# A change to a kernel

A Trainium2 kernel in raw Bass. Each change is traced through the code before it is run; then its result is given, and at the end why.

## The inputs

From the reference program:

~~~python
D_MODEL = 1024
BATCH = 1
SEQ = 256
DEPTH = 2
HEAD_DIM = 64
ROPE_DIM = HEAD_DIM // 4
ROPE_THETA = 500000.0
NORM_EPS = 1e-6
Q_BLOCK = 128
A_HEADS = D_MODEL // 128
A_WIDTH = A_HEADS * HEAD_DIM
A_PATTERNS = ((128, 1), (512, 4), (2048, 16))
B_WIDTH = D_MODEL - A_WIDTH
B_GROUP = 16
B_GROUPS = B_WIDTH // B_GROUP
B_STATE = 64
DT_MIN = 1e-3
DT_MAX = 1e-1
C_HEADS = D_MODEL // HEAD_DIM
C_NOPE = HEAD_DIM - ROPE_DIM
C_VDIM = HEAD_DIM
C_LATENT = D_MODEL // 4
IDX_HEADS = 8
IDX_DIM = 64
TOPK_MAX = 256
C_SPLITS = (C_HEADS * ROPE_DIM, C_HEADS * C_NOPE, C_LATENT, ROPE_DIM, IDX_HEADS * IDX_DIM, IDX_DIM)
C_IN = sum(C_SPLITS) + IDX_HEADS
FF_DENSE = ((8 * D_MODEL // 3 + 127) // 128) * 128
N_EXPERTS = 8
TOP_K_EXPERTS = 2
FF_EXPERT = 7 * D_MODEL // 2
kernel_name = 'hybrid_dilated_s5_dsa_moe_adaln'
~~~

The reference program's inputs, by name, type and shape:

~~~text
x: float32 [1, 256, 1024]
c: float32 [1, 1024]
w_ada: float32 [2, 1024, 6144]
b_ada: float32 [2, 6144]
g_mix: float32 [2, 1024]
g_ffn: float32 [2, 1024]
g_final: float32 [1024]
e_w_in: float32 [1, 1024, 2048]
e_w_out: float32 [1, 1024, 1024]
s5_a_re: float32 [1, 32, 64]
s5_a_im: float32 [1, 32, 64]
s5_log_dt: float32 [1, 32]
s5_b_re: float32 [1, 32, 64, 16]
s5_b_im: float32 [1, 32, 64, 16]
s5_c_re: float32 [1, 32, 16, 64]
s5_c_im: float32 [1, 32, 16, 64]
s5_d: float32 [1, 32, 16]
s5_w_glu: float32 [1, 512, 512]
s5_b_glu: float32 [1, 512]
ff_w_gate: float32 [1, 1024, 2816]
ff_w_up: float32 [1, 1024, 2816]
ff_w_down: float32 [1, 2816, 1024]
o_w_in: float32 [1, 1024, 1880]
o_w_out: float32 [1, 1024, 1024]
mla_g_kv: float32 [1, 256]
mla_w_uk: float32 [1, 256, 16, 48]
mla_w_uv: float32 [1, 256, 16, 64]
moe_w_router: float32 [1, 1024, 8]
moe_b_router: float32 [1, 8]
moe_w_gate: float32 [1, 8, 1024, 3584]
moe_w_up: float32 [1, 8, 1024, 3584]
moe_w_down: float32 [1, 8, 3584, 1024]
~~~

## The kernel

This version passes the check below. Parts that the changes do not touch are left out, as marked.

~~~python
import numpy as np
from contextlib import ExitStack
import concourse.bass as bass
from concourse import mybir
F32 = mybir.dt.float32
F32R = mybir.dt.float32r
U32 = mybir.dt.uint32
I32 = mybir.dt.int32
ALU = mybir.AluOpType
ACT = mybir.ActivationFunctionType
AX = mybir.AxisListType
P = 128
D = 1024
S = 256
NT = S // P
KD = D // P
# ... lines 17 to 30 left out
FF = 2816
FW = 512
FB = (FF + FW - 1) // FW
FL = FF - (FB - 1) * FW
# ... lines 35 to 40 left out
NCI = 4
NS0, NS1 = 5, 7
BROWS = 2 * 6 * KD
# ... lines 44 to 53 left out
C_ID, C_ONE, C_TRI = 0, P, 2 * P
# ... lines 55 to 96 left out
        self.eng, self.sem, self.n = eng, sem, 0
# ... lines 98 to 114 left out
def trunk(nc, A, out):
    ctx = ExitStack()
    with ctx:
        def sb(name, shape, dt=F32):
            return ctx.enter_context(nc.sbuf_tensor(name, shape, dt))
        def sem(name):
            return ctx.enter_context(nc.semaphore(name))
# ... lines 122 to 125 left out
        c_col = sb("c_col", [P, KD])
        g_col = sb("g_col", [P, 4, KD])
        bias_rows = sb("bias_rows", [P, P])
        mod_a = sb("mod_a", [P, 2, KD])
        mod_b = sb("mod_b", [P, 2, KD])
# ... lines 131 to 139 left out
        AT_UT, AT_ADA, AT_WIDE, AT_WORK = 0, KD * S, KD * S + 6 * D, KD * S + 6 * D + 2 * SLOT
# ... lines 141 to 145 left out
        ada = at("ada", AT_ADA, [P, 6 * D])
# ... lines 147 to 151 left out
        ps = [ctx.enter_context(nc.psum_tensor(f"ps{i}", [P, 512], F32)) for i in range(8)]
        ident = cst[:, C_ID:C_ID + P]
        ones = cst[:, C_ONE:C_ONE + P]
# ... lines 155 to 205 left out
        WI = Region(ada[:, 2 * 4 * S:2 * 4 * S + 2048], 2048)
# ... lines 207 to 235 left out
        f_ready = sem("f_ready")
        late_in = sem("late_in")
        fill = [sem(f"slot{i}_filled") for i in range(NS1)]
# ... lines 239 to 244 stand in the diff
        mod_summed = sem("mod_summed")
        mod_ready = sem("mod_ready")
        gate_ready = sem("gate_ready")
# ... lines 248 to 305 left out
        q_i = W1.take(NT, IH, HD)
        k_iw = W1.take(NT, 2 * HD + IH)
        selneg = W1.take(KW)
# ... lines 309 to 315 stand in the diff
        kT1 = WA1.take(8, S)
        v1 = WA1.take(NT, D)
        WX = Region(ada, 2 * 8 * S, 8 * S)
# ... lines 319 to 322 left out
        mid = W2.take(NT, FW)
# ... lines 324 to 348 left out
        rt = bias_rows[:, 0:NT * 48].rearrange("p (t i) -> p t i", t=NT)
        possel = W3.take(NT, E + 1)
        comb = W3.take(NT, E + 1)
        jobs = W3.take(3 * E)
        final_y = hn
        w_ada = A["w_ada"]
# ... lines 355 to 361 stand in the diff
        def push(slot, pieces, user):
            before = last[slot]
            fills[slot] += 16 * len(pieces)
            chunks = users["split"]
            users[user] += NCI if user == "split" else 1
            last[slot] = (user, users[user])
# ... lines 368 to 372 left out
        def item(srcs, k, n, user):
            s = n_item[0] % NS0
            n_item[0] += 1
# ... lines 376 to 384 stand in the diff
        HALVES = [(sec, half) for sec in (0, 1, 3, 4, 2, 5) for half in range(2)]
        for sec, half in HALVES[:4]:
            ada_item(0, sec, half)
        n_first = len(stream) + 1
        e_in = {i: e_in_item(i) for i in (3, 0, 1, 2)}
        glu_w = item(A["s5_w_glu"][0], 4, 512, "weights")
        for sec, half in HALVES[4:]:
            ada_item(0, sec, half)
        e_out = [item(A["e_w_out"][0, :, i * 512:(i + 1) * 512], KD, 512, "weights") for i in range(2)]
        def ff_pieces(kind, b, slot, n=FW):
            if kind in ("gate", "up"):
                return [(block_ap(slot, KD, n), kp(A["ff_w_" + kind][0])[:, :, bass.ds(b * FW, n)])]
            return [(block_ap(slot, n // P, D), kp(A["ff_w_down"][0, bass.ds(b * FW, n), :]))]
        FFK = ("gate", "down", "up")
        ff_slot = {k: (n_item[0] + j) % NS0 for k, j in (("gate", 0), ("up", 1), ("down", 3))}
        n_item[0] += 2
# ... lines 401 to 415 stand in the diff
        ff_last1 = {k: last[ff_slot[k]] for k in FFK}
        ff_chunks1 = users["split"]
        ff_chunk = {k: NCI * j for j, k in enumerate(FFK)}
        CB = 3 * NCI
        for k in FFK:
            fills[ff_slot[k]] += 16 * (FB - 1)
        users["split"] += CB * (FB - 1)
        for k in FFK:
            last[ff_slot[k]] = ("split", users["split"] - CB + ff_chunk[k] + NCI)
        stream.clear()
        ff_last = ff_static(("down",), FB - 1, FL)
        NQI, NCK, NQ0, NQ1 = IH * HD, LAT + ROPE + HD + IH, 256 + 2 * NOPE, 7 * NOPE
        o_w_in = kp(A["o_w_in"][0])
        def o_item(n, *cols):
# ... lines 430 to 435 left out
            return (n, push(s, pieces, "split"))
# ... lines 437 to 439 left out
        s = n_item[0] % NS0
        n_item[0] += 1
        uk_ap = slot_ap(s)[:, 0:2 * 768].rearrange("p (k n) -> p k n", k=2)
# ... lines 443 to 449 stand in the diff
        moe_last0 = list(last)
        moe_order = [(n_item[0] + j) % NS0 for j in range(NS0)]
        moe_c0 = users["split"]
        moe_fill0 = list(fills)
        moe_items = [("gate", 0), ("up", 0)]
        for b in range(1, MB):
            moe_items += [("gate", b), ("up", b), ("down", b - 1)]
        moe_items += [("down", MB - 1)]
# ... lines 458 to 461 left out
        moe_at = {it: i for i, it in enumerate(moe_items)}
        def ff_chunk_of(n):
            return lambda slot, c: (slot_ap(slot)[:, 2 * c * n:(2 * c + 2) * n], P)
        def ff_half_chunk(slot, c):
# ... lines 466 to 472 stand in the diff
        s5_dt = sem("s5_dt")
        s5_x = sem("s5_x")
        s5_mag = sem("s5_mag")
# ... lines 476 to 516 left out
        def _(sp):
            def load(entry):
                slot, pieces, before = entry
                if before is not None:
                    sp.wait_ge(used[before[0]], before[1])
                for dst, src in pieces:
                    sp.dma_start(dst, src).then_inc(fill[slot], 16)
            def small(name, src):
                at_, n = rows_at[name]
                sp.dma_start(vec_rows[at_:at_ + n, :], src.rearrange("o (k p) -> (o k) p", p=P)).then_inc(rows_in, 16)
# ... lines 527 to 530 left out
            sp.dma_start(bias_rows[0:BROWS, :], A["b_ada"].rearrange("l (k p) -> (l k) p", p=P)).then_inc(bias_in, 16)
            for e in static_before[:n_first]:
                load(e)
            sp.dma_start(cst[:, P:C_COS], A["consts"][:, P:C_COS]).then_inc(tables_in, 16)
            for e in static_before[n_first:]:
                load(e)
            def ff_load(k, b, n=FW):
                pieces = ff_pieces("down", b - 1, ff_slot[k]) if k == "down" else ff_pieces(k, b, ff_slot[k], n)
                for dst, src in pieces:
                    sp.dma_start(dst, src).then_inc(fill[ff_slot[k]], 16)
# ... lines 541 to 555 stand in the diff
                kind, b = moe_items[m]
                s = m % NS1
                if kind == "down":
                    src = A["moe_w_down"][0, bass.ds(e, 1), b * 512:(b + 1) * 512, :]
                    sp.dma_start(block_ap(s, 4, D), src.rearrange("e (k p) n -> p (e k) n", p=P)).then_inc(fill[s], 16)
                else:
                    src = A["moe_w_" + kind][0, bass.ds(e, 1), :, b * 512:(b + 1) * 512]
                    sp.dma_start(block_ap(s, KD, 512), src.rearrange("e (k p) n -> p (e k) n", p=P)).then_inc(fill[s], 16)
            for m in moe_order:
                sp.wait_ge(used[moe_last0[m][0]], moe_last0[m][1])
                moe_load(m, 0)
            sp.wait_ge(router_done, 1)
            for m in range(NS0, NS1):
                moe_load(m, 0)
            def moe_wait(m, e):
                sp.wait_ge(lo_ready, e * CE + (moe_c0 + NCI * (m - NS1 + 1)))
            with sp.Fori(0, E - 1) as e:
# ... lines 573 to 581 left out
            sp.wait_ge(tables_ready, 1)
            with sp.If(sp.value_load(job_tab[0:1, 2 * E:2 * E + 1], min_val=0, max_val=E) > 0):
                with sp.Fori(0, E) as e:
                    n_e = sp.value_load(job_tab[0:1, bass.ds(e, 1)], min_val=0, max_val=S)
                    with sp.If(n_e > OVER):
                        job = sp.value_load(job_tab[0:1, bass.ds(e + E, 1)], min_val=E, max_val=2 * E)
# ... lines 588 to 590 left out
            for t in range(NT):
                sp.wait_ge(y_final, t + 1)
                sp.dma_start(out_tok[:, t, :], final_y[:, t, :]).then_inc(out_stored, 16)
            sp.wait_ge(out_stored, 16 * NT)
        @block.gpsimd
        def _(pool):
# ... lines 597 to 601 left out
            def add(o, a, b):
# ... lines 603 to 610 left out
            with nc.allow_non_contiguous_dma(reason="small parameters"):
                pool.dma_start(w_r[:, :, :], A["moe_w_router"][0].rearrange("(k p) e -> p k e", p=P)).then_inc(late_in, 16)
                pool.dma_start(b_r[:, :], A["moe_b_router"].broadcast_to([P, E])).then_inc(late_in, 16)
# ... lines 614 to 625 left out
            nc.gpsimd.tensor_tensor(par(DEN), par(DEN), par(T2), ALU.add).then_inc(s5_den, 1)
            pool.wait_ge(cs_ready, 1)
            def power(n):
# ... lines 629 to 634 left out
                nc.gpsimd.tensor_scalar(powers[:, n + 1, 1, :], par(T2), 2.0, 0.0, ALU.mult, ALU.add).then_inc(powers_ready, 1)
# ... lines 636 to 661 left out
            pool.dma_start(gate_row[:, 0, :], A["g_final"].unsqueeze(0).broadcast_to([P, D])).then_inc(late_in, 16)
        @block.tensor
        def _(pe):
            mm = nc.tensor.matmul
            pending = [False]
            def release(w):
                if pending[0]:
                    w.then_inc(weights_used, int(pending[0]))
                    pending[0] = False
            def mm3(o, xh, xl, wh, wl, start, stop):
                mm(o, xh, wh, start=start, stop=False)
                mm(o, xh, wl, start=False, stop=False)
                return mm(o, xl, wh, start=False, stop=stop)
            def tr(o, i):
                n = i.shape[0]
                return nc.tensor.transpose(o, i, ident[0:n, 0:n])
            def s5_transposes():
                pe.wait_ge(s5_pads, 8)
                for i, bank in enumerate((5, 6, 7, 4)):
                    if i == 3:
                        pe.wait_ge(mod_ready, 1)
                    pad = (b_pad, c_pad)[i // 2]
                    for t in range(4):
                        w = tr(ps[bank][:, t * P:(t + 1) * P], pad[:, i % 2, t, :])
                    w.then_inc(s5_padT, 1)
            def matvec(i, bank):
                (ap, got), row = ada_items[i]
                arrived(got)
                for k in range(KD):
                    j = 32 * (k % 4)
                    w = mm(ps[bank][j:j + 32, :], c_col[:, k:k + 1].broadcast_to([P, 32]), ap[:, k, :],
                           start=k < 4, stop=False, tile_position=(0, j))
                    if k == 0:
                        release(w)
                for q in range(4):
                    j = 32 * q
                    w = mm(ps[bank][j:j + 32, q * P:(q + 1) * P], ident[0:BROWS, row + q:row + q + 1].broadcast_to([BROWS, 32]),
                           bias_rows[0:BROWS, :], start=False, stop=True, tile_position=(0, j))
                w.then_inc(ada_done, 1)
            def columns_of(i, part, bank, c):
                pe.wait_ge(part_ready, i + 1)
# ... lines 703 to 708 stand in the diff
            def norm(n, t, base=0):
                pe.wait_ge(hn_ready, NT * n + t + 1)
                for k in range(KD):
# ... lines 712 to 722 left out
            def arrived(got):
                pe.wait_ge(fill[got[0]], got[1])
            def scores_pair(n, qT_, kT_, pair, first=False):
                if not first:
                    pe.wait_ge(max_ready, n)
                for t in range(NT):
                    for i in range(2):
                        r = slice(HD * i, HD * i + HD)
                        w = mm(ps[i][:, KOFF[t]:KOFF[t] + KEYS[t]], qT_[r, pair, t * P:(t + 1) * P],
                               kT_[r, pair, 0:KEYS[t]], start=True, stop=True)
                        if t == 0 and i == 0:
                            release(w)
# ... lines 735 to 760 left out
            mm(ps[6][:, 0:G_S5], row_one, row_dt, start=True, stop=True).then_inc(dt_ready, 1)
# ... lines 762 to 773 left out
            columns_of(3, parts0[:, 3, :], 4, 12).then_inc(mod_summed, 1)
            pe.wait_ge(part_ready, 4)
            s5_transposes()
            pe.wait_ge(uT_ready, 8)
            def s_proj(c):
                ap, got = e_in[3]
# ... lines 780 to 786 left out
            def qkv(s):
                i, t, k = s // 16, (s % 16) // 8, s % 8
                ap, got = e_in[i]
# ... lines 790 to 862 left out
            def ada_step(i):
                part = parts_b[:, i % 2, :]
                if i < 4:
                    columns_of(4 + i, part, 7, 4 * i).then_inc(mod_summed, 1)
                else:
                    if i == 4:
                        pe.wait_ge(mod_ready, 2)
                    else:
                        pe.wait_ge(gate_ready, i - 4)
                    gate_of(4 + i, part, 7)
            def glu():
                pe.wait_ge(y_ready, 4)
                ap, got = glu_w
# ... lines 876 to 882 left out
            for pair in range(A_HEADS // 2):
# ... lines 884 to 888 left out
                else:
                    weigh_pair(a - 2, v_tok, pair - 1, 0)
                    ada_step(a - 2)
                for hh in (a, a + 1):
# ... lines 893 to 895 left out
                    else:
                        pe.wait_ge(part_ready, 4 + hh)
                    matvec(4 + hh, 6)
                    if hh == a and pair:
                        ada_step(a - 1)
            def e_out_part(n, t, ks):
                ap, got = e_out[n]
                arrived(got)
                for k in ks:
                    w = mm(ps[2 * n + t][:, :], catT[:, k, t * P:(t + 1) * P], ap[:, k, :], start=k == 4, stop=k == 3)
                    if k == ks[0]:
                        release(w)
                if 3 in ks:
                    w.then_inc(mix_out_done, 1)
            ada_step(A_HEADS - 2)
# ... lines 911 to 915 left out
            ada_step(A_HEADS - 1)
# ... lines 917 to 919 left out
            pe.wait_ge(gate_ready, 4)
            e_out_part(0, 0, (0, 1, 2, 3))
            e_out_part(1, 0, (0, 1, 2, 3))
            e_out_part(0, 1, (0, 1, 2, 3))
# ... lines 924 to 930 stand in the diff
                    for j, k in enumerate(ks):
                        w = mm3(o, xh(k, t), xl(k, t), rhs(w_hi, c, j), rhs(w_lo, c, j),
                                first and j == 0, final and j == len(ks) - 1)
# ... lines 934 to 942 left out
            def rows_of(q, bank, n, t, norm_n):
                for c in range(NCI):
                    pe.wait_ge(lo_ready, q + c + 1)
                    if c % 2 == 0:
                        pe.wait_ge(x_ready, 4 * (norm_n - 1) + 2 * t + c // 2 + 1)
                    for j in range(2):
                        k = 2 * c + j
                        w = mm3(ps[bank][:, 0:n], xh(k, t), xl(k, t), halves(n)(w_hi, c, j), halves(n)(w_lo, c, j),
                                k == 0, k == KD - 1)
                    if t == NT - 1:
                        w.then_inc(chunk_done, 1)
            def ff_T(u0, n=FW):
                for t in range(NT):
                    pe.wait_ge(mid_ready, u0 + t + 1)
                    for i in range(n // P):
                        w = tr(ps[2 + t][:, i * P:(i + 1) * P], mid[:, t, i * P:(i + 1) * P])
                    w.then_inc(midT_done, 1)
            def ff_down(q, u0, first):
                pe.wait_ge(midT_ready, u0 + 2)
                for c in range(NCI):
                    pe.wait_ge(lo_ready, q + c + 1)
                    for half in range(2):
                        a = half * 512
                        for t in range(NT):
                            w = mm3(ps[4 + 2 * t + half][:, :], mT_hi[:, t, c, :], mT_lo[:, t, c, :],
                                    w_hi[:, c, a:a + 512], w_lo[:, c, a:a + 512], first and c == 0, False)
                    w.then_inc(chunk_done, 1)
            def ff_down_last(q, u0):
                pe.wait_ge(midT_ready, u0 + 2)
                for c in range(NCI):
                    i, half = c // 2, c % 2
                    pe.wait_ge(lo_ready, q + c + 1)
# ... lines 975 to 978 left out
            def ff_block(i, first, n=FW):
                q = i * CB + ff_chunks1
                u0 = i * NT
                pe.wait_ge(silu_done, u0 + 2)
# ... lines 983 to 1014 stand in the diff
            o_rows(o_ck, (2, 3))
            o_rows(o_q[0], (4, 5))
            pe.wait_ge(ki_ready, 2)
# ... lines 1018 to 1028 left out
            def logits(pr):
# ... lines 1030 to 1033 left out
                for t in range(NT):
                    for i in range(2):
                        r = slice(HD * i, HD * i + HD)
                        w = mm(ps[2 + i][:, KOFF[t]:KOFF[t] + KEYS[t]], qiT[r, pr, t * P:(t + 1) * P], kiT[r, 0:KEYS[t]],
# ... lines 1038 to 1059 left out
            for i in range(4):
                t, half = i // 2, i % 2
                for k in range(2):
                    w = mm(ps[4 + i][:, 0:384], ckvT[:, k, t * P:(t + 1) * P], uk_ap[:, k, half * 384:(half + 1) * 384],
                           start=k == 0, stop=k == 1)
                    release(w)
# ... lines 1066 to 1068 left out
            for i in range(4):
                t, half = i // 2, i % 2
                for k in range(2):
                    w = mm(ps[i][:, :], ckvT[:, k, t * P:(t + 1) * P], uv_ap[:, k, half * 512:(half + 1) * 512],
# ... lines 1073 to 1077 left out
            for i, src in enumerate((q_tok, kcat)):
                for pr in range(8):
                    if i and pr % 2 == 0:
                        pe.wait_ge(qkT_ready, 4 + pr // 2 + 1)
                    for t in range(NT):
                        w = tr(ps[4 + pr // 2][:, (pr % 2) * S + t * P:(pr % 2) * S + (t + 1) * P],
                               src[:, t, 2 * pr:2 * pr + 2, :].rearrange("p h d -> p (h d)"))
                        release(w)
                    if pr % 2:
                        w.then_inc(qkT_done, 1)
            pe.wait_ge(v_ready, 4)
            pe.wait_ge(qkT_ready, 12)
# ... lines 1090 to 1118 stand in the diff
            def o_out_part(n, t):
                ap, got = o_out[n]
                arrived(got)
                for k in range(KD):
                    w = mm(ps[4 + 2 * n + t][:, :], ctxT[:, k, t * P:(t + 1) * P], ap[:, k, :], start=k == 0, stop=k == KD - 1)
                w.then_inc(mix_out_done, 1)
            def router(t):
                pe.wait_ge(uT_ready, 40 + KD * (t + 1))
                for k in range(KD):
                    w = mm(ps[4][:, t * E:(t + 1) * E], uT[:, k, t * P:(t + 1) * P], w_r[:, k, :],
                           start=k == 0, stop=k == KD - 1)
                    release(w)
                return w
            pe.wait_ge(gate_ready, 6)
# ... lines 1133 to 1144 left out
            mm(ps[5][:, 0:E], tri, member(0), start=True, stop=True)
            mm(ps[5][:, E:2 * E], tri, member(1), start=True, stop=False)
            mm(ps[5][:, E:2 * E], ones, member(0), start=False, stop=True)
            mm(ps[5][:, 2 * E:3 * E], ones, member(0), start=True, stop=False)
            mm(ps[5][:, 2 * E:3 * E], ones, member(1), start=False, stop=True).then_inc(pos_done, 1)
            def gather(g):
                pe.wait_ge(sel_ready, g + 1)
                for bank in range(2):
                    for k in range(4):
                        o = ps[6 + bank][:, k * P:(k + 1) * P]
                        d = slice((4 * bank + k) * P, (4 * bank + k + 1) * P)
# ... lines 1156 to 1164 left out
            def expert(job, g, gather_next):
# ... lines 1166 to 1178 left out
                def down(b, cs=range(NCI)):
                    pe.wait_ge(midT_ready, unit(b) + 1)
                    for c in cs:
                        pe.wait_ge(lo_ready, chunks("down", b) + (c + 1))
# ... lines 1183 to 1236 left out
        def _(act):
# ... lines 1238 to 1243 left out
            act.dma_start(ident, A["consts"][:, C_ID:C_ID + P]).then_inc(ident_in, 16)
# ... lines 1245 to 1254 left out
            fn(c_col[:, :], turned("c"), ACT.Silu).then_inc(c_ready, 1)
# ... lines 1256 to 1283 left out
            def s5_weights():
                for i, (dst, scale) in enumerate(((s5_bT[:, 0], 1.0), (s5_bT[:, 1], 1.0), (s5_cT[:, 0], 1.0),
                                                  (s5_cT[:, 1], -1.0), (s5_cT[:, 2], -1.0))):
                    bank = ps[(5, 6, 7, 7, 4)[i]]
                    act.wait_ge(s5_padT, (1, 2, 3, 3, 4)[i])
                    fn(dst, bank[:, :].rearrange("p (t q) -> p t q", t=4), ACT.Copy, scale=scale).then_inc(s5_wT_ready, 1)
            def part_out(i, part, bank, summed=0):
                act.wait_ge(ada_done, i + 1)
                if summed:
                    act.wait_ge(mod_summed, summed)
                fn(part, ps[bank][:, :], ACT.Copy).then_inc(part_ready, 1)
            def gate_out(row, half, bank, summed):
                act.wait_ge(mod_summed, summed)
                fn(gate_row[:, row, half * 512:(half + 1) * 512], ps[bank][:, :], ACT.Copy).then_inc(gate_ready, 1)
# ... lines 1298 to 1314 left out
            def norm_first_out():
                act.wait_ge(mod_ready, 1)
                for k in (0, 1, 4, 5):
                    act.wait_ge(hnT_done, k // 2 + 1)
                    fn(uT[:, k, :], ps[k // 2][:, (k % 2) * S:(k % 2 + 1) * S], ACT.Identity, scale=mod_a[:, 0, k:k + 1],
                       bias=mod_b[:, 0, k:k + 1]).then_inc(uT_ready, 1)
            def norm_out(n, t, base=0):
                m = n % 2
                act.wait_ge(mod_ready, n + 1)
                act.wait_ge(hnT_done, 4 * n + 2 * t + 1)
                for k in range(4):
                    fn(uT[:, k, t * P:(t + 1) * P], ps[base + 2 * t][:, k * P:(k + 1) * P], ACT.Identity,
                       scale=mod_a[:, m, k:k + 1], bias=mod_b[:, m, k:k + 1]).then_inc(uT_ready, 1)
# ... lines 1328 to 1338 left out
            def arrived(slot, value):
                act.wait_ge(fill[slot], value)
# ... lines 1341 to 1395 left out
            for pair in range(A_HEADS // 2):
# ... lines 1397 to 1409 left out
                part_out(4 + a, parts_b[:, 0, :], 6, a if a >= 2 else 0)
                if pair == 3:
                    gate_out(0, 1, 7, 7)
# ... lines 1413 to 1418 left out
            part_out(4 + A_HEADS - 1, parts_b[:, 1, :], 6, A_HEADS - 1)
            gate_out(1, 0, 7, 8)
            head_out(A_HEADS - 1, catT, A_HEADS // 2 - 1)
            gate_out(1, 1, 7, 9)
# ... lines 1423 to 1426 left out
            def silus(u0, w=FW):
                for t in range(NT):
                    fn(mid[:, t, 0:w], ps[t][:, 0:w], ACT.Silu).then_inc(silu_done, 1)
            def midT_high(u0, w=FW):
# ... lines 1431 to 1433 left out
            def ff_block(i, w=FW):
                q = i * CB + ff_chunks1
                v = lambda k: (ff_slot[k], i * 16 + (ff_fill1[k] + 16))
                item_high(q, *v("gate"), ff_chunk_of(w))
                midT_high(i * NT)
                item_high(q + NCI, *v("down"), moe_chunk)
                act.wait_ge(chunk_done, q + NCI)
                silus(i * NT + NT, w)
                item_high(q + 2 * NCI, *v("up"), ff_chunk_of(w))
            item_high(ff_first["gate"][2], *ff_first["gate"][:2], ff_chunk_of(FW))
            roots()
# ... lines 1445 to 1462 stand in the diff
            def o_high(it, chunks=range(NCI)):
                n, (slot, value, q) = it
                item_high(q, slot, value, ff_chunk_of(n), chunks)
# ... lines 1466 to 1515 left out
            for t in range(NT):
                act.wait_ge(kr_ready, t + 1)
                fn(kcat[:, t, :, 0:ROPE], kr_t[:, t, :].unsqueeze(1).broadcast_to([P, C_HEADS, ROPE]), ACT.Copy).then_inc(kr_set, 1)
# ... lines 1519 to 1532 left out
            exps(A_HEADS, True)
            exps(A_HEADS + 1, True)
            for pair in range(C_HEADS // 2):
# ... lines 1536 to 1545 stand in the diff
                    exps(n + 3, True)
                if pair:
                    head_out(n - 1, ctxT, pair - 1)
            head_out(A_HEADS + C_HEADS - 1, ctxT, C_HEADS // 2 - 1)
# ... lines 1550 to 1557 left out
            UF = FB * NT
            def slots_in(g):
                for i in range(2):
                    act.wait_ge(gather_done, g * 2 + (i + 1))
                    for k in range(4 * i, 4 * i + 4):
                        w = fn(x_e[:, k, :], ps[6 + i][:, (k % 4) * P:(k % 4 + 1) * P], ACT.Identity, scale=mod_a[:, 1, k:k + 1],
                               bias=mod_b[:, 1, k:k + 1])
# ... lines 1565 to 1569 left out
            def expert(job, g, gather_next):
                def convert(kind, b, cs=range(NCI)):
                    m = moe_at[kind, b]
                    item_high(job * CE + (moe_c0 + NCI * m), m % NS1,
                              job * (16 * PER) + (moe_fill0[m % NS1] + 16 * (m // NS1 + 1)), moe_chunk, cs)
                def silu_of(b):
                    act.wait_ge(chunk_done, job * CE + (moe_c0 + NCI * (moe_at["gate", b] + 1)))
# ... lines 1577 to 1603 left out
                if gather_next:
                    act.wait_ge(chunk_done, job * CE + (moe_c0 + NCI * (moe_at["up", MB - 1] + 1)))
                    slots_high(g + 1)
                convert("down", MB - 1, (2, 3))
# ... lines 1608 to 1613 left out
            with act.Fori(0, E) as e:
# ... lines 1615 to 1617 left out
            with act.If(n_over > 0):
                with act.Fori(0, E) as e:
# ... lines 1620 to 1629 left out
        def _(dve):
# ... lines 1631 to 1636 left out
            V.memset(row_one, 1.0)
            V.memset(eps[:, :], EPS).then_inc(eps_ready, 1)
            def columns(i, layer, summed, bank):
# ... lines 1640 to 1645 stand in the diff
                dve.wait_ge(hi_ready, q + 1)
                f = src.free_size()
                V.tensor_tensor(w_lo[0:n, c, 0:f], src, w_hi[0:n, c, 0:f].bitcast(F32), ALU.subtract).then_inc(lo_ready, 1)
            def item_low(q, slot, chunk, chunks=range(NCI)):
                for c in chunks:
                    low(q + c, c, *chunk(slot, c))
# ... lines 1652 to 1657 left out
            def norm_first_out():
                for k in (2, 3, 6, 7):
                    dve.wait_ge(hnT_done, k // 2 + 1)
                    V.tensor_scalar(uT[:, k, :], ps[k // 2][:, (k % 2) * S:(k % 2 + 1) * S], mod_a[:, 0, k:k + 1],
                                    mod_b[:, 0, k:k + 1], ALU.mult, ALU.add).then_inc(uT_ready, 1)
            def norm_out(n, t, base=0):
                m = n % 2
                dve.wait_ge(hnT_done, 4 * n + 2 * t + 2)
                for k in range(4, KD):
                    V.tensor_scalar(uT[:, k, t * P:(t + 1) * P], ps[base + 2 * t + 1][:, (k - 4) * P:(k - 3) * P],
                                    mod_a[:, m, k:k + 1], mod_b[:, m, k:k + 1], ALU.mult, ALU.add).then_inc(uT_ready, 1)
# ... lines 1669 to 1674 left out
            def rope(dst, src, t, n, sem_):
# ... lines 1676 to 1682 left out
                V.tensor_tensor(dst[:, :, HALF:ROPE], a, b, ALU.add).then_inc(sem_, 1)
# ... lines 1684 to 1709 left out
            def residual(t, gates, m, banks, base=None):
                dve.wait_ge(gate_ready, gates)
                for n in range(2):
# ... lines 1713 to 1717 left out
                    V.tensor_tensor(x, x, y, ALU.add).then_inc(h_ready, 1)
# ... lines 1719 to 1722 left out
            V.tensor_scalar(par(KK), par(ANG), 1 / (2 * np.pi), ROUND, ALU.mult, ALU.add).then_inc(s5_x, 1)
# ... lines 1724 to 1736 left out
            V.tensor_scalar(powers[:, 0, 0, :], par(CS), -2.0, 1.0, ALU.mult, ALU.add).then_inc(cs_ready, 1)
            dve.wait_ge(cs_ready, 1)
            def level(n):
# ... lines 1740 to 1749 left out
                if n == NLEV - 1:
                    columns(0, 0, 1, 4)
                    dve.wait_ge(mod_ready, 1)
# ... lines 1753 to 1812 left out
            def y_before_gelu(t):
                dve.wait_ge(y_part_done, 4 * t + 4)
                V.scalar_tensor_tensor(s5_y[:, t, :], s_inT[:, t, :], s5_d[:, t:t + 1], ps[7][:, (t % 2) * S:(t % 2 + 1) * S],
                                       ALU.mult, ALU.add).then_inc(y_pre, 1)
# ... lines 1817 to 1826 left out
            for pair in range(A_HEADS // 2):
# ... lines 1828 to 1833 left out
                for c in ((), (0, 1), (2, 3), ())[pair]:
                    t = hn.rearrange("p t d -> p (t d)")[:, c * S:(c + 1) * S]
                    dve.wait_ge(glu_exp, c + 1)
                    chained(V.tensor_scalar(t, t, 1.0, 3e38, ALU.add, ALU.min))
                    chained(V.reciprocal(t, t))
                    V.tensor_tensor(catT[:, 4 + c, :], t, s5_y[:, c, :], ALU.mult).then_inc(glu_ready, 1)
                if pair == 2:
                    columns(1, 0, 5, 7)
            item_low(ff_first["gate"][2], ff_first["gate"][0], ff_chunk_of(FW))
            for t in range(NT):
# ... lines 1844 to 1846 left out
                dve.wait_ge(mod_ready, 2)
                norm_split(1, t)
            item_low(ff_first["up"][2], ff_first["up"][0], ff_chunk_of(FW))
            def mids(u0, q, w=FW):
# ... lines 1851 to 1853 left out
                    V.tensor_tensor(mid[:, t, 0:w], mid[:, t, 0:w], ps[2 + t][:, 0:w], ALU.mult).then_inc(mid_ready, 1)
            def midT_low(u0, w=FW):
                for t in range(NT):
# ... lines 1857 to 1874 stand in the diff
            dve.wait_ge(chunk_done, ff_last["down"][2] + NCI)
            def o_low(it, chunks=range(NCI)):
                n, (slot, _, q) = it
                item_low(q, slot, ff_chunk_of(n), chunks)
# ... lines 1879 to 1901 left out
            def add_score(i):
                dve.wait_ge(relu_ready, i + 1)
                dve.wait_ge(ki_ready, 2)
                for t in range(NT):
# ... lines 1906 to 1909 left out
                    else:
                        w = V.scalar_tensor_tensor(score[:, c], sm[:, i % 2, c], wi, score[:, c], ALU.mult, ALU.add)
                w.then_inc(score_added, 1)
                dve.wait_ge(score_added, i + 1)
            o_low(o_qi)
            for t in range(NT):
                residual(t, 4, 1, (4 + 2 * t, 5 + 2 * t))
# ... lines 1917 to 1923 stand in the diff
            o_low(o_ck)
            q_index(0)
            o_low(o_q[0], (0,))
# ... lines 1927 to 1950 left out
            chained(V.tensor_tensor(score, score, cst[:, C_CB:C_CB + KW], ALU.add))
# ... lines 1952 to 1964 left out
            for pair in range(C_HEADS // 2):
                n = A_HEADS + 2 * pair
                weights_sum(n, True)
                weights_sum(n + 1, True)
# ... lines 1969 to 1976 stand in the diff
                norm_scale(3, t, 9 + t)
                dve.wait_ge(mod_ready, 4)
                norm_out(3, t)
            dve.wait_ge(router_done, 1)
            for t in range(NT):
                step(V.tensor_tensor(lg[:, t, :], ps[4][:, t * E:(t + 1) * E], b_r[:, :], ALU.add))
# ... lines 1983 to 1998 left out
            V.tensor_tensor(rt[:, :, 16:24], rt[:, :, 0:8], rt[:, :, 8:16], ALU.add).then_inc(member_ready, 1)
            dve.wait_ge(gap_exp, 1)
            chained(V.tensor_scalar(rt[:, :, 42:43], rt[:, :, 40:41], 1.0, None, ALU.add))
            chained(V.reciprocal(rt[:, :, 43:44], rt[:, :, 42:43]))
            chained(V.tensor_tensor(rt[:, :, 44:45], rt[:, :, 40:41], rt[:, :, 43:44], ALU.mult))
            for t in range(NT):
                chained(V.tensor_scalar(comb[:, t, 0:E], rt[:, t, 0:8], rt[:, t, 43:44], None, ALU.mult))
                chained(V.scalar_tensor_tensor(comb[:, t, 0:E], rt[:, t, 8:16], rt[:, t, 44:45], comb[:, t, 0:E], ALU.mult, ALU.add))
            dve.wait_ge(pos_done, 1)
            dve.wait_ge(member_ready, 1)
            for t in range(NT):
                chained(V.scalar_tensor_tensor(possel[:, t, 0:E], ps[5][:, t * E:(t + 1) * E], 1.0, rt[:, t, 16:24], ALU.add, ALU.mult))
            chained(V.tensor_scalar(possel[:, :, 0:E], possel[:, :, 0:E], -1.0, None, ALU.add))
# ... lines 2012 to 2040 left out
            def back(g, job):
# ... lines 2042 to 2044 left out
            def expert(job, e_next, g, gather_next):
# ... lines 2046 to 2048 left out
                def mids_of(b):
                    dve.wait_ge(chunk_done, job * CE + (moe_c0 + NCI * (moe_at["up", b] + 1)))
# ... lines 2051 to 2092 left out
            dve.wait_ge(gate_ready, 8)
# ... lines 2094 to 2103 left out
            def scattered(job, t, half, bank):
                dve.wait_ge(scatter_done, job * 4 + (2 * t + half + 1))
                y = h[:, t, half * 512:(half + 1) * 512]
                V.tensor_tensor(y, y, ps[bank][:, :], ALU.add).then_inc(scatter_added, 1)
# ... lines 2108 to 2165 left out
~~~

## The check

Each version is built for the chip and then run in the instruction-level simulator with its race detector on. The run must end, and the outputs must be finite and agree with the reference within bounds. A version can fail by a data race, a semaphore race, a deadlock, NaN or inf, wrong values, a read of memory that it has not written, or a refusal by the build. The simulator fills memory that was never written with NaN and refuses most reads of bytes that still belong to an earlier tile.

## Change 1, to the kernel above

~~~diff
--- before.py
+++ after.py
@@ -239,6 +239,7 @@
         weights_used = sem("weights_used")
         ada_done = sem("ada_done")
         part_ready = sem("part_ready")
+        gemv_steps, gemv_done = sem("gemv_steps"), sem("gemv_done")
         hi_ready, lo_ready, chunk_done = sem("hi_ready"), sem("lo_ready"), sem("chunk_done")
         dve_steps, act_steps, pool_steps = sem("dve_steps"), sem("act_steps"), sem("pool_steps")
         c_ready = sem("c_ready")
@@ -309,7 +310,7 @@
         kr_t = W1.take(NT, ROPE)
         score = W1.take(KW)
         top8 = W1.take(NT, 8)
-        parts1 = ada[:, 0:4 * 512].rearrange("p (i n) -> p i n", i=4)
+        parts1 = ada[:, 0:8 * 512].rearrange("p (i n) -> p i n", i=8)
         parts2 = q_tok.rearrange("p t h d -> p (t h d)")[:, 0:2 * 512].rearrange("p (i n) -> p i n", i=2)
         WA1 = Region(ada, 6 * D)
         qT1 = WA1.take(8, S)
@@ -355,7 +356,7 @@
         kp = lambda ap: ap.rearrange("(k p) n -> p k n", p=P)
         stream = []
         fills = [0] * NS1
-        users = {"weights": 0, "ada": 0, "split": 0}
+        users = {"weights": 0, "ada": 0, "gemv": 0, "split": 0}
         last = [None] * NS1
         def slot_ap(s):
             return ring[:, s, :] if s < NS0 else ring_more[:, s - NS0, :]
@@ -376,9 +377,9 @@
             got = push(s, [(block_ap(s, k, n), kp(srcs))], user)
             return (block_ap(s, k, n), got)
         ada_items = []
-        def ada_item(layer, sec, half):
+        def ada_item(layer, sec, half, user="ada"):
             a = sec * D + half * 512
-            got = item(w_ada[layer, :, a:a + 512], KD, 512, "ada")
+            got = item(w_ada[layer, :, a:a + 512], KD, 512, user)
             ada_items.append((got, (layer * 6 + sec) * KD + half * 4))
         def e_in_item(i):
             return item(A["e_w_in"][0, :, i * 512:(i + 1) * 512], KD, 512, "weights")
@@ -401,15 +402,16 @@
         def ff_static(kinds, b, n=FW):
             return {k: push(ff_slot[k], ff_pieces(k, b, ff_slot[k], n), "split") for k in kinds}
         ff_first = ff_static(("gate", "up"), 0)
-        ada_item(1, *HALVES[0])
+        HALVES1 = [(sec, half) for sec in range(6) for half in range(2)]
+        ada_item(1, *HALVES1[0], "gemv")
         n_item[0] += 1
-        ada_item(1, *HALVES[1])
+        ada_item(1, *HALVES1[1], "gemv")
         static_before = list(stream)
         stream.clear()
         n_then = n_item[0]
-        for (sec, half), back in zip(HALVES[2:4], (3, 1)):
+        for (sec, half), back in zip(HALVES1[2:8], (3, 1) * 3):
             n_item[0] = n_then - back
-            ada_item(1, sec, half)
+            ada_item(1, sec, half, "gemv")
         n_item[0] = n_then
         static_mid = list(stream)
         ff_fill1 = {k: fills[ff_slot[k]] for k in FFK}
@@ -443,7 +445,7 @@
         uv_ap = slot_ap(s)[:, 2 * 768:2 * 1792].rearrange("p (k n) -> p k n", k=2)
         ukv = push(s, [(uk_ap, A["mla_w_uk"][0].rearrange("(k p) a b -> p k (a b)", p=P)),
                        (uv_ap, A["mla_w_uv"][0].rearrange("(k p) a b -> p k (a b)", p=P))], "weights")
-        for sec, half in ((2, 0), (2, 1), (3, 0), (3, 1), (4, 0), (4, 1), (5, 0), (5, 1)):
+        for sec, half in HALVES1[8:]:
             ada_item(1, sec, half)
         o_out = [item(A["o_w_out"][0, :, i * 512:(i + 1) * 512], KD, 512, "weights") for i in range(2)]
         static_after = list(stream)
@@ -466,7 +468,7 @@
             return slot_ap(slot)[:, c * 512:(c + 1) * 512], P
         def moe_chunk(slot, c):
             return slot_ap(slot)[:, c * CHUNK:(c + 1) * CHUNK], P
-        used = {"weights": weights_used, "ada": ada_done, "split": lo_ready}
+        used = {"weights": weights_used, "ada": ada_done, "gemv": gemv_done, "split": lo_ready}
         block = ctx.enter_context(nc.Block())
         x_tok = A["x"].rearrange("o (t p) d -> p (o t) d", p=P)
         out_tok = out.rearrange("o (t p) d -> p (o t) d", p=P)
@@ -541,15 +543,13 @@
             for k in FFK:
                 sp.wait_ge(used[ff_last1[k][0]], ff_last1[k][1])
                 ff_load(k, 1)
-            for e in static_mid:
-                load(e)
-            with sp.Fori(0, FB - 3) as i:
+            mid_at = {(2 + i // 2, ("down", "up")[i % 2]): e for i, e in enumerate(static_mid)}
+            for b in range(2, FB):
                 for k in FFK:
-                    sp.wait_ge(lo_ready, i * CB + (ff_chunks1 + ff_chunk[k] + NCI))
-                    ff_load(k, i + 2)
-            for k in FFK:
-                sp.wait_ge(lo_ready, (FB - 3) * CB + (ff_chunks1 + ff_chunk[k] + NCI))
-                ff_load(k, FB - 1, FL)
+                    sp.wait_ge(lo_ready, (b - 2) * CB + (ff_chunks1 + ff_chunk[k] + NCI))
+                    ff_load(k, b, FW if b < FB - 1 else FL)
+                    if (b, k) in mid_at:
+                        load(mid_at[b, k])
             for e in static_after:
                 load(e)
             def moe_load(m, e):
@@ -703,6 +703,21 @@
                 for q in range(4):
                     w = mm(ps[bank][:, c + q:c + q + 1], part[:, q * P:(q + 1) * P], sel_col, start=True, stop=True)
                 return w
+            def gemv_columns(i, bank, c):
+                row = ada_items[i][1]
+                mm(ps[bank][:, c:c + 4], bias_rows[0:BROWS, :], ident[0:BROWS, row:row + 4], start=True, stop=False)
+                for q in range(4):
+                    w = mm(ps[bank][:, c + q:c + q + 1], parts1[:, i - 12, q * P:(q + 1) * P], ones[:, 0:1],
+                           start=False, stop=True)
+                return w
+            def gemv_gate(i, bank):
+                pe.wait_ge(gemv_done, i - 11)
+                row = ada_items[i][1]
+                mm(ps[bank][:, :], ones, parts1[:, i - 12, :], start=True, stop=False)
+                for q in range(4):
+                    w = mm(ps[bank][:, q * P:(q + 1) * P], ident[0:BROWS, row + q:row + q + 1].broadcast_to([BROWS, P]),
+                           bias_rows[0:BROWS, :], start=False, stop=True)
+                w.then_inc(mod_summed, 1)
             def gate_of(i, part, bank):
                 pe.wait_ge(part_ready, i + 1)
                 mm(ps[bank][:, :], sel_col.broadcast_to([P, P]), part, start=True, stop=True).then_inc(mod_summed, 1)
@@ -924,7 +939,6 @@
             norm(1, 0, 4)
             e_out_part(1, 1, (0, 1, 2, 3))
             pending[0] = 2
-            matvec(12, 2)
             def chunk_mm(q, c, outs, xh, xl, ks, rhs, n, first, final, signal=True):
                 pe.wait_ge(lo_ready, q + 1)
                 for t, o in enumerate(outs):
@@ -983,32 +997,30 @@
                 rows(q, (0, 1), n, (0, 1))
                 ff_T(u0)
                 rows(q, (0, 1), n, (2, 3))
-                if first:
-                    pe.wait_ge(part_ready, 14)
                 ff_down(q + NCI, u0, first)
                 rows(q + 2 * NCI, (2, 3), n, range(NCI))
             rows_of(ff_first["gate"][2], 0, FW, 0, 1)
             norm(1, 1, 4)
             rows_of(ff_first["gate"][2], 1, FW, 1, 1)
-            pe.wait_ge(part_ready, 13)
             rows(ff_first["up"][2], (2, 3), FW, range(NCI))
-            matvec(13, 6)
             ff_block(0, True)
             with pe.Fori(1, FB - 2) as i:
                 ff_block(i, False)
             ff_block(FB - 2, False, FL)
             pe.wait_ge(silu_done, FB * NT)
-            matvec(14, 0)
-            matvec(15, 1)
+            gemv_gate(16, 0)
+            gemv_gate(17, 1)
             ff_T((FB - 1) * NT, FL)
             ff_down_last(ff_last["down"][2], (FB - 1) * NT)
-            pe.wait_ge(part_ready, 16)
+            pe.wait_ge(gemv_done, 8)
             for i in range(4):
-                w = columns_of(12 + i, parts1[:, i, :], 2, 4 * i)
-            w.then_inc(mod_summed, 1)
+                gemv_columns(12 + i, 2, 4 * i)
+            gemv_columns(18, 2, 16)
+            gemv_columns(19, 2, 20).then_inc(mod_summed, 1)
             norm(2, 0, 4)
             norm(2, 1, 4)
             o_rows = lambda it, banks, chunks=range(NCI): rows(it[1][2], banks, it[0], chunks)
+            pe.wait_ge(gate_ready, 6)
             for t in range(NT):
                 rows_of(o_qi[1][2], t, NQI, t, 2)
             pe.wait_ge(mod_ready, 3)
@@ -1090,29 +1102,27 @@
             scores_pair(A_HEADS, qT1, kT1, 0, True)
             def ada_step(i):
                 part = parts2[:, i % 2, :]
-                if i in (0, 1, 6, 7):
-                    if i == 1:
-                        pe.wait_ge(gate_ready, 5)
-                    if i == 6:
-                        pe.wait_ge(mod_ready, 4)
-                    if i == 7:
-                        pe.wait_ge(gate_ready, 7)
-                    gate_of(16 + i, part, 7)
+                if i < 2:
+                    columns_of(12 + i, part, 7, 4 * i).then_inc(mod_summed, 1)
                 else:
                     if i == 2:
-                        pe.wait_ge(gate_ready, 6)
-                    columns_of(16 + i, part, 7, 4 * (i - 2)).then_inc(mod_summed, 1)
+                        pe.wait_ge(mod_ready, 4)
+                    else:
+                        pe.wait_ge(gate_ready, 7)
+                    gate_of(12 + i, part, 7)
             for pair in range(C_HEADS // 2):
                 n = A_HEADS + 2 * pair
-                if pair:
-                    pe.wait_ge(part_ready, 16 + pair)
-                matvec(16 + pair, 6)
+                if pair % 2 == 0:
+                    if pair:
+                        pe.wait_ge(part_ready, 12 + pair // 2)
+                    matvec(20 + pair // 2, 6)
                 if pair + 1 < C_HEADS // 2:
                     scores_pair(n + 2, qT1, kT1, pair + 1)
                 if pair:
                     weigh_pair(n - 2, v1, pair - 1, 4)
                 probsT(n)
-                ada_step(pair)
+                if pair % 2 == 0:
+                    ada_step(pair // 2)
                 probsT(n + 1)
             weigh_pair(A_HEADS + C_HEADS - 2, v1, C_HEADS // 2 - 1, 4)
             pe.wait_ge(cat_ready, 12)
@@ -1445,18 +1455,15 @@
             for t in range(NT):
                 act.wait_ge(h_ready, 2 * t + 2)
                 rms(h[:, t, :], hn[:, t, :], D, t)
-                if t:
-                    part_out(12, parts1[:, 0, :], 2)
                 norm_hi(1, t)
             item_high(ff_first["up"][2], *ff_first["up"][:2], ff_chunk_of(FW))
             act.wait_ge(chunk_done, NCI)
             silus(0)
-            part_out(13, parts1[:, 1, :], 6)
             with act.Fori(0, FB - 2) as i:
                 ff_block(i)
             ff_block(FB - 2, FL)
-            part_out(14, parts1[:, 2, :], 0)
-            part_out(15, parts1[:, 3, :], 1)
+            gate_out(0, 0, 0, 10)
+            gate_out(0, 1, 1, 11)
             midT_high((FB - 1) * NT, FL)
             item_high(ff_last["down"][2], *ff_last["down"][:2], ff_half_chunk)
             roots()
@@ -1536,10 +1543,11 @@
                 n = A_HEADS + 2 * pair
                 probs(n)
                 probs(n + 1)
-                part_out(16 + pair, parts2[:, pair % 2, :], 6, (0, 0, 11, 12, 13, 14, 15, 16)[pair])
+                if pair % 2 == 0:
+                    part_out(12 + pair // 2, parts2[:, pair // 2 % 2, :], 6, (0, 0, 13, 14)[pair // 2])
                 probsT_out(n)
-                if pair in (0, 1, 6, 7):
-                    gate_out(pair // 4, pair % 2, 7, (11, 12, 0, 0, 0, 0, 17, 18)[pair])
+                if pair in (4, 6):
+                    gate_out(1, pair // 2 - 2, 7, 13 + pair // 2)
                 probsT_out(n + 1)
                 if pair + 1 < C_HEADS // 2:
                     exps(n + 2, True)
@@ -1640,6 +1648,8 @@
                 dve.wait_ge(mod_summed, summed)
                 m = ps[bank][:, 0:2 * KD].rearrange("p (a k) -> p a k", a=2)
                 step(V.tensor_copy(mod_b[:, i, :], m[:, 0, :]))
+                if (i, layer) == (0, 1):
+                    step(V.tensor_copy(mod_b[:, 1, :], ps[bank][:, 2 * KD:3 * KD]))
                 V.scalar_tensor_tensor(mod_a[:, i, :], m[:, 1, :], 1.0, g_col[:, 2 * i + layer, :], ALU.add,
                                        ALU.mult).then_inc(mod_ready, 1)
             def low(q, c, src, n=P):
@@ -1857,18 +1867,40 @@
                     dve.wait_ge(midT_hi_ready, u0 + t + 1)
                     V.tensor_tensor(mT_lo[:, t, 0:w // P, :], ps[2 + t][:, 0:w].rearrange("p (i t) -> p i t", t=P),
                                     mT_hi[:, t, 0:w // P, :].bitcast(F32), ALU.subtract).then_inc(midT_ready, 1)
-            def ff_block(i, w=FW):
+            def gemv(i, k):
+                (ap, got), _ = ada_items[i]
+                acc = parts1[:, i - 12, :]
+                if k == 0:
+                    dve.wait_ge(fill[got[0]], got[1])
+                    w = V.tensor_scalar(acc, ap[:, 0, :], c_col[:, 0:1], None, ALU.mult)
+                else:
+                    dve.wait_ge(gemv_steps, (i - 12) * (KD - 1) + k)
+                    w = V.scalar_tensor_tensor(acc, ap[:, k, :], c_col[:, k:k + 1], acc, ALU.mult, ALU.add)
+                if k == KD - 1:
+                    w.then_inc(gemv_done, 1)
+                else:
+                    w.then_inc(gemv_steps, 1)
+            def ff_block(i, w=FW, gemvs=True):
                 q = i * CB + ff_chunks1
-                item_low(q, ff_slot["gate"], ff_chunk_of(w), (0, 1))
+                a = 12 + 2 * i
+                def split(kind, c, *steps):
+                    item_low(q + FFK.index(kind) * NCI, ff_slot[kind], moe_chunk if kind == "down" else ff_chunk_of(w), (c,))
+                    if gemvs:
+                        for s in steps:
+                            gemv(*s)
+                split("gate", 0, (a, 0))
+                split("gate", 1, (a, 1))
                 mids(i * NT, q)
-                item_low(q, ff_slot["gate"], ff_chunk_of(w), (2, 3))
+                split("gate", 2, (a, 2))
+                split("gate", 3, (a, 3))
                 midT_low(i * NT)
-                item_low(q + NCI, ff_slot["down"], moe_chunk)
-                item_low(q + 2 * NCI, ff_slot["up"], ff_chunk_of(w))
-            ff_block(0)
-            with dve.Fori(1, FB - 2) as i:
+                for c in range(NCI):
+                    split("down", c, (a, 4 + c))
+                for c in range(NCI):
+                    split("up", c, (a + 1, 2 * c), (a + 1, 2 * c + 1))
+            for i in range(FB - 2):
                 ff_block(i)
-            ff_block(FB - 2, FL)
+            ff_block(FB - 2, FL, False)
             mids((FB - 1) * NT, ff_last["down"][2], FL)
             midT_low((FB - 1) * NT, FL)
             item_low(ff_last["down"][2], ff_last["down"][0], ff_half_chunk)
@@ -1917,7 +1949,7 @@
             for t in range(NT):
                 dve.wait_ge(h_ready, 4 + 2 * t + 2)
                 norm_scale(2, t, 5 + t)
-            columns(0, 1, 10, 2)
+            columns(0, 1, 12, 2)
             dve.wait_ge(mod_ready, 3)
             for t in range(NT):
                 norm_split(2, t)
@@ -1969,8 +2001,10 @@
                 if pair + 1 < C_HEADS // 2:
                     mask_max(n + 2, selneg)
                     mask_max(n + 3, selneg)
-                if pair == 6:
-                    columns(1, 1, 16, 7)
+                if pair == 3:
+                    dve.wait_ge(mod_summed, 14)
+                    V.scalar_tensor_tensor(mod_a[:, 1, :], ps[7][:, 0:KD], 1.0, g_col[:, 3, :], ALU.add,
+                                           ALU.mult).then_inc(mod_ready, 1)
             for t in range(NT):
                 residual(t, 6, 0, (4 + t, 6 + t), 4)
                 dve.wait_ge(h_ready, 8 + 2 * t + 2)
~~~

### Trace

1. The diff, in order.
- New semaphores gemv_steps, gemv_done. parts1 grows from ada[:, 0:2048] to ada[:, 0:4096].
- A "gemv" user. Layer-1 items are taken from HALVES1; items 12–19 become "gemv", 20–23 stay "ada".
- SP unrolls the FF loads and interleaves static_mid.
- PE gains gemv_columns and gemv_gate. It loses matvec(12,2), (13,6), (14,0), (15,1) and the waits on part_ready 13, 14, 16; it gains waits on gemv_done 8 and gate_ready 6.
- The attention steps on banks 6, 7 shrink to four. ACT part_out and gate_out are renumbered.
- DVE columns(0,1) also fills mod_b[:,1]; gemv runs inside four unrolled ff_blocks; pair 3 builds mod_a[:,1].

2. Slots. Four ada items take 0–3; e_in takes 4,0,1,2; glu 3; eight ada items 4,0,1,2,3,4,0,1; e_out 2 and 3. n_item is 19, so gate=4, up=0, down=2, and n_item becomes 21. Item 12 takes slot 1, item 13 slot 3. The static_mid items 14–19 alternate slots 1 and 3. Weights users are 4+1+2=7, so item 13 waits for weights_used 7 and the first down load in slot 2 waits for 6.

3. gemv counts. Item 12: k=0..6 bring gemv_steps to 1..7, k=1 waits 1 and k=7 waits 7. Item 13: k=0 gives 8, and k=1 waits 7+1=8. Item 19: k=7 waits 49+7=56, reached by eight times seven. Each chained read of acc waits on its predecessor, as same-engine read-after-write requires.

4. Does SP deadlock on item 14? At b=2 it waits gemv_done 1, given at down c=3 of block 0. Item 15 waits gemv_done 2, given at the end of block 0. At b=3 items 16, 17 wait 3 and 4 from block 1; at b=4 items 18, 19 wait 5 and 6 from block 2. Items 14 and 15 are needed only in block 1. No cycle here. lo_ready targets equal the old formula with i=b-2.

5. Arithmetic. gemv leaves per-partition partial sums. Ones against parts1 columns sums partitions; ident against bias_rows adds bias row+j. In gemv_columns the bias matmul starts four columns and the sums accumulate. The Trainium skill's PSUM page says a start clears bits over the bank, not data, so finished groups at columns 0..23 survive. gemv_gate starts the whole width, then adds four bias pieces.

6. parts1 overlap. WI is ada[:, 2048:4096] and qT1, kT1 cover 0:4096. qT1 and kT1 are built for layer 1 after parts1's reads, which precede mod_summed 12 and mod_ready 3. WI's takes are left out; nothing else printed writes it during the FF.

7. mod_summed. Layer 0 gives 9. Gates 16, 17 give 10, 11, matching gate_out(…,10) and (…,11); columns give 12, matching columns(0,1,12,2). Attention gives 13, 14, then gates 15, 16; gate_out at pairs 4 and 6 computes 13+2 and 13+3. gate_ready goes 4→6→8, matching the final wait for 8.

8. part_ready and ada_done. Layer 0 gives 12 each. matvec(20) makes ada_done 13, matching part_out(12); pair 2 waits part_ready 13 before reusing bank 6. columns_of(12) waits part_ready 13. Pair 4 waits mod_ready 4, produced by DVE in pair 3 after mod_summed 14 from PE's pair 2; no cycle. parts2 alternates 0,1,0,1 with waits 13 and 14 on reuse.

9. Banks. Banks 0, 1 carry gates after silu_done 12; the added gate_ready 6 wait protects them before rows_of(o_qi). Bank 2 is free after ff_down_last's midT_ready wait. The FF waits on part_ready 13 and 14 guarded only the removed matvec banks.

10. The removed matvec(12,2) also carried something else. The lines are `pending[0] = 2` directly followed by the deleted `matvec(12, 2)`, whose k==0 ran `release(w)`: `w.then_inc(weights_used, int(pending[0]))`. That was the increment of 2 reporting both e_out slots free. Which later instruction carries it now?

11. Following PE from there: rows_of(gate,0) has no release in its printed body. norm(1,1,4) has a body partly left out. rows_of(gate,1) has none. rows(up) goes through chunk_mm, whose printed matmul is mm3, with its tail left out. ff_T and ff_down print none. matvec(13,6), another possible carrier, is deleted too, and gemv_gate and gemv_columns have none. The next printed release calls stand in the uk loop, the q/k transposes, scores_pair and matvec(20), all in layer 1.

12. Consequence on the printed lines. weights_used stays at 5. SP stops in static_before at item 13, waiting for 7. It never issues ff_load(gate,1), nor down or up of block 1. ACT ff_block(0) waits on fill of slot 4 for the gate; hi_ready does not move, DVE's split("gate", 0) waits, and PE waits on lo_ready in ff_block(0). PE cannot reach a layer-1 release. The cycle is PE → SP → ACT → DVE → PE. Only a release in the left-out tails of norm or chunk_mm would break it, and rows_of, the sibling of chunk_mm, has none.

13. Remaining: c_col is read by DVE after a chain through PE's layer-0 matvecs. The first mod_b[:,1] overwrite follows layer-0 norm use. Neither raises a fault.

14. Weighing: counts, banks and arithmetic of the new path hold. The lost carrier of weights_used += 2 is the one fault found, and it would stop every schedule. The forecast is a deadlock, with doubt resting on the left-out lines of chunk_mm and norm.

Verdict before the run: it deadlocks (chance of passing: 36 in 100).

### Result

The version deadlocked.

~~~text
DeadlockException: Deadlock detected!
simulate(): machine quiescent with 44 timeline(s) still parked — deadlock:
  core 0 I-115: parked on SemWait { wait: SyncWait { sync_type: semaphore, id: 123, ant_name: Some("weights_used"), wait_mode: sem_ge_imm, wait_value: Some(7), wait_reg: None }, receive_overhead_ns: 0 }
  core 0 I-1528: parked on SemWait { wait: SyncWait { sync_type: semaphore, id: 129, ant_name: Some("lo_ready"), wait_mode: sem_ge_imm, wait_value: Some(9), wait_reg: None }, receive_overhead_ns: 29 }
~~~

## Trying a fix

Steps 10 to 12 found this: I-115 parks on `weights_used` 7, the count left at 5, and I-1528 on `lo_ready` 9, block 0's first chunk after eight. A later matmul must carry the 2; `rows_of` runs first among printed bodies, before any block.

~~~diff
--- before.py
+++ after.py
@@ -964,4 +964,5 @@
                         w = mm3(ps[bank][:, 0:n], xh(k, t), xl(k, t), halves(n)(w_hi, c, j), halves(n)(w_lo, c, j),
                                 k == 0, k == KD - 1)
+                        release(w)
                     if t == NT - 1:
                         w.then_inc(chunk_done, 1)
~~~

The first `mm3` of `rows_of` for tile 0 follows every `e_out` matmul and needs only loads issued before item 13, so it can raise `weights_used` from 5 to 7. Later calls find `pending[0]` false and add nothing, so the totals hold. The remaining risk lies in what the deadlock hid: the wider `parts1` over `WI`, whose takes are not printed, and the first use of the gemv sums. Passing is likely. Chance of passing: 77 in 100.

The patched version stopped with an error in the simulator.

~~~text
RuntimeError: I-2073: start=False matmul into ps0 outside an open accumulation group in that PSUM bank (none started, already stopped, or the data belongs to another group): missing start=True?
~~~

### A second try, on top of the first

The first fault is gone: the run gets past `weights_used` 7, and one that it hid now shows. I-2073 is a `start=False` matmul into ps0 with no group open. Of the changed lines only `gemv_gate(16, 0)` writes bank 0. Its `ones` matmul opens one group over the whole width, then the four bias matmuls each carry `stop=True`. The one for q=0 closes the group, so the one for q=1 finds it stopped. The printed `matvec` stops four times too, but in four partition quadrants, once per group. `gemv_columns` slips alike: one start over four columns and four stops. This repair stops each group once, at q=3. Extra starts would not do: in `gemv_gate` they would overwrite the sums that the bias joins.

~~~diff
--- before.py
+++ after.py
@@ -709,5 +709,5 @@
                 for q in range(4):
                     w = mm(ps[bank][:, c + q:c + q + 1], parts1[:, i - 12, q * P:(q + 1) * P], ones[:, 0:1],
-                           start=False, stop=True)
+                           start=False, stop=q == 3)
                 return w
             def gemv_gate(i, bank):
@@ -717,5 +717,5 @@
                 for q in range(4):
                     w = mm(ps[bank][:, q * P:(q + 1) * P], ident[0:BROWS, row + q:row + q + 1].broadcast_to([BROWS, P]),
-                           bias_rows[0:BROWS, :], start=False, stop=True)
+                           bias_rows[0:BROWS, :], start=False, stop=q == 3)
                 w.then_inc(mod_summed, 1)
             def gate_of(i, part, bank):
~~~

Each group now has one start and one stop, and the increments still ride on the last matmul. `matvec` already closes a full-width group with a matmul over one quarter of its columns, and `part_out` reads the whole bank afterwards, so a partial last write should suffice. No count or space changes. What remains unseen is layer 1: the new slot order and the values. Passing is more likely than not. Chance of passing: 77 in 100.

The patched version passed the check.

The run confirms that the release in `rows_of` and one `stop` per group together pass the check; it was not run on a chip. The first patch cures the deadlock. The second ends the early close of the group, to which only the check objects. No run tested the `gemv_columns` hunk alone. The patch keeps the whole change, though the `e_out` slots are now reported free only after `rows_of` has waited for `lo_ready` and `x_ready`.

## Why change 1 failed

A wait needs an increment that can be issued without that wait having passed; this follows from the code. Before the change the k == 0 matmul of `matvec(12, 2)` carried the deferred 2, directly after the last `e_out` matmul. The change deleted that call and kept `pending[0] = 2`. A chip would hang too, since the Trainium skill's page on debugging hangs names unsatisfiable semaphore waits as a cause.

The second fault has its own rule, as the simulator's error puts it for matmuls like these: a `start=False` matmul must fall in a group that is still open in its PSUM bank, and here a `stop=True` closes it. `matvec` was protected because each of its four bias matmuls closes its own partition quadrant. Each new helper opens one group and then stops it four times; the run stopped at `gemv_gate`, before `gemv_columns` was reached. This rule is the check's: the Trainium skill's PSUM page says that setting the last-matmul flag has no observable effect on hardware, so on this point alone the sums would come out the same there.

The trace in hindsight. The forecast of a deadlock was right. Step 10 decided it, by asking what else the removed `matvec(12, 2)` carried; step 12 followed the lost increment to the stop.

Step 11 rested partly on the left-out tails of `norm` and `chunk_mm`. The first result settles that neither releases the 2 in time.

Step 5 followed the starts and the sums of `gemv_columns` and `gemv_gate` but not their four `stop=True` flags, so step 14 found only one of the two faults, and its finding that the new path holds was too wide for the check. The deadlock hid the second one until the first try. The counts in steps 3, 7 and 8 hold in the patched version.

To carry over. When a change deletes a helper call, list the deferred increments its body carries, such as a `release(w)` for an earlier `pending[0]`. Find the next call that can issue them before any wait that needs their count. In a new accumulation loop, check that no `start=False` matmul follows a `stop=True` of its own group.
